# A change to a kernel

A Trainium2 kernel in raw Bass. Each change is traced through the code before it is run; then its result is given, and at the end why.

## The inputs

From the reference program:

~~~python
D_MODEL = 1024
BATCH = 1
SEQ = 512
DEPTH = 1
N_MIXERS = 3
NORM_EPS = 1e-6
RW_HEAD = 64
RW_HEADS = D_MODEL // RW_HEAD
RW_WIDTH = RW_HEADS * RW_HEAD
RW_DECAY_RANK = 64
RW_AAA_RANK = 64
RW_VRES_RANK = 32
RW_GN_EPS = 64e-5
SSD_EXPAND = 2
SSD_WIDTH = SSD_EXPAND * D_MODEL
SSD_HEAD = 64
SSD_HEADS = SSD_WIDTH // SSD_HEAD
SSD_GROUPS = 8
SSD_STATE = 128
SSD_CONV = 4
SSD_CHUNK = 128
SSD_CONV_DIM = SSD_WIDTH + 2 * SSD_GROUPS * SSD_STATE
SB_HEAD = 64
SB_HEADS = D_MODEL // SB_HEAD
SB_WIDTH = SB_HEADS * SB_HEAD
SB_BLOCK = 128
SB_SCALE = 1.0 / math.sqrt(SB_HEAD)
CTX_LEN = 256
GRID_W = 64
F_WIDTH = D_MODEL // 2
F_GROUPS = 4
F_GROUP_DIM = F_WIDTH // F_GROUPS
HEAD_DIM = 64
NA_WIDTH = D_MODEL - F_WIDTH
NA_HEADS = NA_WIDTH // HEAD_DIM
MIX_WIDTH = F_WIDTH + NA_WIDTH
IN_COLS = 2 * F_WIDTH + 4 * NA_WIDTH
WIN_ROWS_MAX = 8
WIN_COLS = 16
EPS = 1e-6
NEG_INF = -1e30
_drawn_inputs = setup_inputs
def setup_inputs(seed=0):
    out = dict(first_inputs(seed))
    for name, value in second_inputs(seed + 1).items():
        if name != "x":
            out[name + "_2"] = value
    return out
def setup_inputs(seed=0):
    import zlib
    import numpy as np
    out = dict(_drawn_inputs(seed))
    spreads = {}
    factors = {'l0_w_up': 5.234,
     'l0_k_k': 3.035,
     'l0_gn_b': 8.0,
     'norm_g_2': 7.303,
     'b_ada_2': 3.648,
     'q_norm_g_2': 8.0,
     'k_norm_g_2': 8.0,
     'rel_bias_2': 46.808}
    for name, (base, spread) in spreads.items():
        noise = np.random.default_rng([zlib.crc32(name.encode()), seed]).standard_normal(out[name].shape)
        drawn = base * np.exp(spread * noise) if base else spread * noise
        out[name] = __import__('jax').numpy.asarray(drawn.astype(out[name].dtype))
    for name, factor in factors.items():
        out[name] = (out[name] * factor).astype(out[name].dtype)
    return out
~~~

## The kernel

This version passes the check below. Parts that the changes do not touch are left out, as marked.

~~~python
import math
from contextlib import ExitStack
import numpy as np
import concourse.bass as bass
from concourse import mybir
T, D, P = 512, 1024, 128
KT, NT = D // P, T // P
PAIRS, HEADS, HD = 8, 16, 64
BLK = 16
LEVELS = 3
BATCHES, UNITS = 4, 16
GROUPS = NT * 4
# ... lines 13 to 20 left out
CONST = {}
# ... lines 22 to 27 left out
VEC = {n: KT * i for i, n in enumerate(
    ["norm", "mu_r", "mu_w", "mu_k", "mu_v", "mu_a", "mu_g", "w0", "a0", "k_k", "k_a", "r_k", "gn_w", "gn_b",
     "c", "c_ctx", "norm2", "b_shift", "b_scale",
     "b_gate"])}
VEC["q_gain"] = KT * len(VEC)
VEC["k_gain"] = VEC["q_gain"] + 1
VEC_W = VEC["k_gain"] + 1
def shape_constants():
# ... lines 36 to 39 left out
    def put(name, a):
        at, w = CONST[name]
        c[:, at:at + w] = a
    put("ident", np.eye(P, dtype=f))
# ... lines 44 to 46 left out
    for l in range(LEVELS):
        b = BLK << l
# ... lines 49 to 52 left out
    put("blocks", (i // BLK == j // BLK).astype(f))
# ... lines 54 to 62 left out
    order = np.array([r * GW + col for col in range(GW) for r in range(GH)])
    w = 2 * np.pi * ((order[:, None] * order[None, :]) % T) / T
    return c, np.cos(w).astype(f), (-np.sin(w)).astype(f), np.concatenate(near, 1)
def rwkv_then_grid_block(nc, x, vecs, consts, cos_t, nsin_t, near, w_in, w_up, a_up, w_out,
                         ctx_x, w_ada, w_in2, w_four, rel_bias, w_out2, out, lt_dram, inv_dram):
    f32 = mybir.dt.float32
    ALU, ACT, AX = mybir.AluOpType, mybir.ActivationFunctionType, mybir.AxisListType
    MUL, ADD, SUB, MAX = ALU.mult, ALU.add, ALU.subtract, ALU.max
    stack = ExitStack()
# ... lines 72 to 78 stand in the diff
            def __init__(self, at, end):
                self.at, self.end = at, end
            def take(self, width, parts=P):
                at = self.at
                self.at += width
                assert self.at <= self.end, (self.at, self.end)
                return arena[0:parts, at:at + width]
# ... lines 86 to 93 stand in the diff
            return CON[:, at:at + w]
# ... lines 95 to 107 stand in the diff
        F = small(32).rearrange("p (c j) -> p c j", j=4)
        BON = small(64)
        RKB = small(16).rearrange("p (c h) -> p c h", h=2)
        MID = small(12)
        GST = small(64 * 3)
        SILC = small(16).rearrange("p (c k) -> p c k", k=2)
        SILT = small(32)
        MODS = small(48).rearrange("p (c k) -> p c k", k=2)
        GSC = small(16).rearrange("p (c k) -> p c k", k=2)
# ... lines 117 to 122 stand in the diff
        roomA = Room(base, END)
        AR = roomA.take(8192).rearrange("p (s c t) -> p s c t", s=2, c=KT)
        KB = roomA.take(4096).rearrange("p (c t) -> p c t", c=KT)
        AB = roomA.take(4096).rearrange("p (c t) -> p c t", c=KT)
# ... lines 127 to 130 left out
        b0 = roomA.at
        DX = roomA.take(4096).rearrange("p (c t) -> p c t", c=KT)
        XI = [roomA.take(4096).rearrange("p (c t) -> p c t", c=KT) for _ in range(2)]
        b1 = roomA.at
# ... lines 135 to 145 left out
        LTB = arena[:, xi0 + 3072:xi0 + 3328].rearrange("p (a b) -> p a b", a=BLK)
        XO = arena[:, xi0 + 3328:xi0 + 3840].rearrange("p (s a b) -> p s a b", s=2, a=BLK)
        XTMP = arena[:, xi0 + 3840:xi0 + 4096]
        SQ = arena[:, xi0 + 3072:xi0 + 4096]
        GM = [arena[:, at:at + 2048].rearrange("p (u n) -> p u n", u=4) for at in (b0, b0 + 2048, xi1)]
        XS = arena[:, xi1 + 2048:xi1 + 4096].rearrange("p (g u s n) -> p g u s n", g=2, u=4, s=2)
        roomB2 = Room(b1, END)
# ... lines 153 to 156 left out
        RH = roomB2.take(256).rearrange("p (q n) -> p q n", q=2)
        SA = roomB2.take(256).rearrange("p (q n) -> p q n", q=2)
        ST = roomB2.take(1024).rearrange("p (c n) -> p c n", c=PAIRS)
        STMP = roomB2.take(256).rearrange("p (q n) -> p q n", q=2)
# ... lines 161 to 167 stand in the diff
        xn_flat = dlo.take(4096)
        XN = xn_flat.rearrange("p (t n) -> p t n", t=NT)
        UC = xn_flat.rearrange("p (t s n) -> p t s n", t=NT, s=2)
        OUTB = [xn_flat[:, 512 * i:512 * i + 512].rearrange("p (j n) -> p j n", j=2) for i in range(4)]
        xr_at = dlo.at
# ... lines 173 to 184 left out
        dhi = Room(b0 + 4096, END)
# ... lines 186 to 189 left out
        pr = dhi.at
# ... lines 191 to 195 left out
        datt = Room(pr, END)
# ... lines 197 to 199 left out
        bank_full = [sem(f"bank_full{b}") for b in range(8)]
        bank_free = [sem(f"bank_free{b}") for b in range(8)]
        weights_here = [sem(f"weights_here{s}") for s in range(3)]
        consts_here, x_here, ups_here, x_again, ctx_here, rel_here, wx_here = [
            sem(n) for n in ("consts_here", "x_here", "ups_here", "x_again", "ctx_here", "rel_here", "wx_here")]
        out_stored = [sem(f"out_stored{i}") for i in range(4)]
        act_steps, dve_steps, pool_steps = sem("act_steps"), sem("dve_steps"), sem("pool_steps")
        act_phase, dve_phase, pool_phase = sem("act_phase"), sem("dve_phase"), sem("pool_phase")
        x_squared, x_scaled, mixed = sem("x_squared"), sem("x_scaled"), sem("mixed")
        k_scaled, k_squared, k_root, kk_done = sem("k_scaled"), sem("k_squared"), sem("k_root"), sem("kk_done")
        csum_ready, decays_ready, a_ready, kmod_ready, rk_ready, kappa_ready, bonus_done = [
            sem(n) for n in ("csum_ready", "decays_ready", "a_ready", "kmod_ready", "rk_ready", "kappa_ready",
                             "bonus_done")]
        vectors_ready, gate_tanh, c_tanh = [sem(n) for n in ("vectors_ready", "gate_tanh", "c_tanh")]
        y_zeroed, ab_ready, inverted, expanded = [sem(n) for n in ("y_zeroed", "ab_ready", "inverted", "expanded")]
        lt_copied, lt_back, inv_out = sem("lt_copied"), sem("lt_back"), sem("inv_out")
# ... lines 216 to 221 stand in the diff
            [sem(f"{n}{h}") for h in range(2)] for n in
            ("rhs_ready", "rhs_copied", "sa_ready", "sa_copied", "ys_ready", "s_updated", "y_copied")]
        centred, gn_squared, gn_sums, gn_root, y_normed, bv_ready, y_gated = [
            sem(n) for n in ("centred", "gn_squared", "gn_sums", "gn_root", "y_normed", "bv_ready", "y_gated")]
        n2_root, cn_root, cn_ready, xn_ready, mods_ready, pads_ready, gdiag_ready = [
            sem(n) for n in ("n2_root", "cn_root", "cn_ready", "xn_ready", "mods_ready", "pads_ready", "gdiag_ready")]
        qk_squared, qk_root, qk_done = sem("qk_squared"), sem("qk_root"), sem("qk_done")
        gate2_tanh, bm_ready, masked, out_ready = [sem(n) for n in ("gate2_tanh", "bm_ready", "masked", "out_ready")]
# ... lines 230 to 242 left out
        class Steps:
            def __init__(self, eng, s):
                self.eng, self.s, self.n = eng, s, 0
            def did(self, ins):
                ins.then_inc(self.s, 1)
                self.n += 1
            def wait(self):
                self.eng.wait_ge(self.s, self.n)
            def own(self, ins):
                self.did(ins)
                self.wait()
        where, uses = {}, [0] * 8
        block_key = {}
        def arrived(eng, key):
            b, n = where[key]
            eng.wait_ge(bank_full[b], n)
            return banks[b]
        def free(ins, key):
            ins.then_inc(bank_free[where[key][0]], 1)
# ... lines 262 to 264 left out
        def others_done(eng, n, mine):
            for s in (act_phase, dve_phase, pool_phase):
                if s is not mine:
                    eng.wait_ge(s, n)
        def halves(ap, b, s):
            v = ap.rearrange("p (m s b) -> p m s b", s=2, b=b)
            return v[:, :, s, :]
        def halves2(ap, b, s):
            v = ap.rearrange("p u (m s b) -> p u m s b", s=2, b=b)
            return v[:, :, :, s, :]
# ... lines 275 to 278 left out
        def _(pe):
            mm = nc.tensor.matmul
            taken = [0]
            def weights():
                n = taken[0]
                taken[0] += 1
                pe.wait_ge(weights_here[n % 3], 16 * (n // 3 + 1))
                return block_view(n)
            def out_bank(key, b):
                if uses[b]:
                    pe.wait_ge(bank_free[b], uses[b])
                uses[b] += 1
                where[key] = (b, uses[b])
                return banks[b]
# ... lines 293 to 296 left out
            def full(ins, key):
                ins.then_inc(bank_full[where[key][0]], 1)
                block_key[taken[0] - 1] = key
            def accumulate(o, lhs, rhs, n=KT):
                for k in range(n):
                    last = mm(o, lhs(k), rhs(k), start=(k == 0), stop=(k == n - 1))
                return last
# ... lines 304 to 317 left out
            for m, name in ((2, "k"), (3, "r")):
                pe.wait_ge(mixed, KT * (m + 1))
                for nb in range(4):
                    w = weights()
                    for h in range(2):
# ... lines 323 to 326 left out
                        if m == 3:
# ... lines 328 to 330 left out
                            ins.then_inc(bank_full[where["kss", c][0]], 1)
# ... lines 332 to 345 left out
            def first_l(c):
                pe.wait_ge(ab_ready, c + 1)
                for h in range(2):
                    o = next_bank(("lt", c, h))
                    lo = HD * h
                    for j in range(NT):
                        at = slice(j * P, (j + 1) * P)
                        last = mm(o[:, at], AB[lo:lo + HD, c, at], AR[lo:lo + HD, 0, c, at], start=True, stop=True,
                                  skip_group_check=True)
                    last.then_inc(bank_full[where["lt", c, h][0]], 1)
            for c in range(KT):
                for s, name in ((0, "w"), (1, "a")):
                    o = next_bank((name, c))
                    mm(o[:, :], UPS[:, s, c * P:(c + 1) * P], LOW[:, s, :], start=True, stop=True)\
                        .then_inc(bank_full[where[name, c][0]], 1)
                w = weights()
                pe.wait_ge(mixed, KT * (5 if c < 4 else 6))
                for h in range(2):
                    if c < 4:
                        o = next_bank(("v", c, h))
                        for i in range(2):
                            t = 2 * h + i
                            last = accumulate(o[:, i * 256:(i + 1) * 256], lambda k: XI[0][:, k, t * P:(t + 1) * P],
                                              lambda k: w[:, k, :])
                        full(last, ("v", c, h))
                    else:
                        cc = 2 * (c - 4) + h
                        o = next_bank(("g", cc))
                        full(accumulate(o[:, :], lambda k: w[:, k, h * P:(h + 1) * P], lambda k: XI[1][:, k, :]),
# ... lines 375 to 387 left out
            def gram_bank(key):
                b = 4 + gram_n[0] % 2
                gram_n[0] += 1
                return out_bank(key, b)
            def gram(g, u):
# ... lines 393 to 395 left out
                at = slice(j * P, (j + 1) * P)
                mm(o[:, 0:256], AB[lo:lo + HD, c, at], AR[lo:lo + HD, :, c, at], start=True, stop=True,
                   skip_group_check=True)
                mm(o[:, 256:512], KB[lo:lo + HD, c, at], AR[lo:lo + HD, :, c, at], start=True, stop=True,
                   skip_group_check=True).then_inc(bank_full[where["gram", g, u][0]], 1)
            def turned(g):
                j, cc = divmod(g, 4)
                o = gram_bank(("turn", g))
                for q in range(2):
                    for s, src in enumerate((AB, KB)):
                        last = nc.tensor.transpose(o[:, (2 * q + s) * P:(2 * q + s + 1) * P],
                                                   src[:, 2 * cc + q, j * P:(j + 1) * P], ident)
                last.then_inc(bank_full[where["turn", g][0]], 1)
            def off_product(g, l, hf):
                n = LEVELS * g + l
                if l == 0:
                    pe.wait_ge(expanded, g + 1)
                if n:
                    pe.wait_ge(x_added[hf], n)
                for i in range(2):
# ... lines 416 to 430 stand in the diff
                    last = mm(o[:, HD:P], y, halves(xt, BLK << l, 1), start=True, stop=True, skip_group_check=True)
                last.then_inc(x_grown[hf], 1)
            def scan_rhs(g, q):
                j, cc = divmod(g, 4)
                c = 2 * cc + q
                o = banks[6 + q][:, 0:P]
                if g:
                    pe.wait_ge(y_copied[q], g)
                    pe.wait_ge(s_updated[q], min(g, GROUPS - 4))
                for i in range(2):
                    stored(pe, ("gram", g, 2 * q + i))
                if j:
                    mm(o, AR[:, 0, c, j * P:(j + 1) * P], ST[:, c, :], start=True, stop=False, skip_group_check=True)
                for i in range(2):
                    last = mm(o[:, i * HD:(i + 1) * HD], GM[g % 3][:, 2 * q + i, 2 * P:3 * P],
                              V[:, j, c * P + i * HD:c * P + (i + 1) * HD], start=(j == 0 and i == 0), stop=(i == 1),
                              skip_group_check=True)
                last.then_inc(rhs_ready[q], 1)
            def scan_sa(g, q):
                pe.wait_ge(rhs_copied[q], g + 1)
                pe.wait_ge(x_added[q], LEVELS * (g + 1))
                for i in range(2):
                    last = mm(banks[6 + q][:, P + i * HD:P + (i + 1) * HD], XS[:, g % 2, 2 * q + i, 1, :],
                              RH[:, q, i * HD:(i + 1) * HD], start=True, stop=True, skip_group_check=True)
                last.then_inc(sa_ready[q], 1)
            def scan_out(g, q):
# ... lines 457 to 459 left out
                o = banks[6 + q][:, 2 * P:3 * P]
                if j:
                    mm(o, AR[:, 1, c, j * P:(j + 1) * P], ST[:, c, :], start=True, stop=False, skip_group_check=True)
                for i in range(2):
                    gm = GM[g % 3][:, 2 * q + i, :]
                    mm(o[:, i * HD:(i + 1) * HD], gm[:, P:2 * P], SA[:, q, i * HD:(i + 1) * HD],
                       start=(j == 0 and i == 0), stop=False, skip_group_check=True)
                    last = mm(o[:, i * HD:(i + 1) * HD], gm[:, 3 * P:4 * P],
                              V[:, j, c * P + i * HD:c * P + (i + 1) * HD], start=False, stop=(i == 1),
                              skip_group_check=True)
                if j < NT - 1:
                    stored(pe, ("turn", g))
                    s = banks[6 + q][:, 3 * P:4 * P]
                    mm(s, BK[:, g % 3, q, 0:P], SA[:, q, :], start=True, stop=False, skip_group_check=True)
# ... lines 474 to 495 stand in the diff
                    pe.wait_ge(y_normed, j + 1)
                    pe.wait_ge(bv_ready, j + 1)
                name, src = ("yT", YT[j]) if piece % 2 == 0 else ("bT", V[:, j, :])
                o = out_bank((name, j, h), 3)
                for i in range(4):
                    last = nc.tensor.transpose(o[:, i * P:(i + 1) * P], src[:, (4 * h + i) * P:(4 * h + i + 1) * P],
                                               ident)
                last.then_inc(bank_full[3], 1)
# ... lines 504 to 507 left out
            for g in range(GROUPS + 5):
                now, nxt, old = g < GROUPS, g + 1 < GROUPS, 0 < g <= GROUPS
                mod = g - 1 if 1 <= g < 9 else g - GROUPS + 7 if g > GROUPS else None
                turning = g >= 8 and g % 4 == 0
                for l in range(LEVELS):
# ... lines 513 to 516 left out
                        gram(g + 1, l)
                    if old and l == 0:
                        scan_rhs(g - 1, 0)
                        scan_rhs(g - 1, 1)
                    if old and l == 1:
# ... lines 522 to 529 stand in the diff
                    if old and l == 0:
                        scan_sa(g - 1, 0)
                        scan_sa(g - 1, 1)
                    if nxt and l == 1:
                        gram(g + 1, 3)
                    if nxt and l == 2:
                        turned(g + 1)
                    if turning:
# ... lines 538 to 543 stand in the diff
                    for j in range(3):
                        pe.wait_ge(y_gated, 2 * (j + 1))
                    pe.wait_ge(wx_here, 16)
                pe.wait_ge(y_gated, 2 * (t + 1))
                for h in range(2):
                    o = next_bank(("o", t, h))
                    for i in range(2):
                        last = accumulate(o[:, i * 256:(i + 1) * 256], lambda k: YG[t][:, k, :],
                                          lambda k: wo[2 * h + i][:, k, :])
                    last.then_inc(bank_full[where["o", t, h][0]], 1)
            def turn_x1(t):
                pe.wait_ge(xn_ready, t + 1)
                for h in range(2):
                    o = next_bank(("xT", t, h))
                    for i in range(4):
                        last = nc.tensor.transpose(o[:, i * P:(i + 1) * P], XN[:, t, (4 * h + i) * P:(4 * h + i + 1) * P],
                                                   ident)
                    last.then_inc(bank_full[where["xT", t, h][0]], 1)
            project_y(0)
            pe.wait_ge(cn_ready, 2)
            for h in range(4):
                o = next_bank(("cT", h))
                for i in range(2):
                    for t in range(2):
                        c = 2 * h + i
                        last = nc.tensor.transpose(o[:, i * 256 + t * P:i * 256 + (t + 1) * P],
                                                   CX[:, t, c * P:(c + 1) * P], ident)
                last.then_inc(bank_full[where["cT", h][0]], 1)
# ... lines 572 to 575 left out
            for n in range(3):
                block_key[taken[0] - 3 + n] = ("o", 3, 1)
# ... lines 578 to 586 left out
            def head_norm(i):
# ... lines 588 to 590 left out
                mm(o[:, 0:n], heads1, DTMP[i % 2][:, 0:n], start=True, stop=True)\
                    .then_inc(bank_full[where["ss", i][0]], 1)
# ... lines 593 to 633 left out
            for t in range(NT):
                for gp in range(2):
# ... lines 636 to 641 left out
                    last.then_inc(bank_full[where["uc", t, gp][0]], 1)
# ... lines 643 to 658 left out
            for h in range(2):
# ... lines 660 to 662 left out
                full_ins.then_inc(bank_full[where["gx", h][0]], 1)
            def scores(n):
# ... lines 665 to 668 left out
                mm(o[:, 0:WIN], q, KTP[lo:lo + HD, h // 2, qt * P:qt * P + WIN], start=True, stop=True,
                   skip_group_check=True)
                mm(o[:, WIN:WIN + CTX], q, CK[lo:lo + HD, h // 2, :], start=True, stop=True, skip_group_check=True)\
                    .then_inc(bank_full[n % 2], 1)
            def turn_probs(n):
# ... lines 674 to 677 left out
                last.then_inc(bank_full[2 + n % 2], 1)
            def take_values(n):
# ... lines 680 to 686 left out
                last.then_inc(bank_full[4], 1) if h == NAH - 1 else last.then_inc(pv_done, 1)
            def turn_out(qt):
# ... lines 689 to 692 left out
                last.then_inc(bank_full[5], 1)
# ... lines 694 to 721 left out
        def _(sp):
# ... lines 723 to 725 left out
            sp.dma_start(VECS, vecs).then_inc(consts_here, 16)
            for n, (src, k, w) in enumerate(stream):
                if n >= 3:
                    key = block_key[n - 3]
                    if isinstance(key, int):
                        sp.wait_ge(mods_block, key)
# ... lines 732 to 737 left out
                if n == 28:
                    sp.wait_ge(ys_ready[0], GROUPS)
                    sp.wait_ge(ys_ready[1], GROUPS)
# ... lines 741 to 759 left out
        def _(act):
# ... lines 761 to 771 left out
            A(SILT[:, 0:16], VECS[:, VEC["c"]:VEC["c"] + 16], ACT.Tanh, scale=0.5).then_inc(c_tanh, 1)
# ... lines 773 to 852 left out
            A(CST[:, 0:1], CST[:, 4:5], ACT.Copy).then_inc(act_phase, 1)
# ... lines 854 to 859 left out
            def copy_turned(g):
                free(A(BK[:, g % 3, :, :], arrived(act, ("turn", g)).rearrange("p (q n) -> p q n", q=2), ACT.Copy),
                     ("turn", g))
            def copy_rhs(g, q):
                act.wait_ge(rhs_ready[q], g + 1)
                A(RH[:, q, :], banks[6 + q][:, 0:P], ACT.Copy).then_inc(rhs_copied[q], 1)
            def copy_sa(g, q):
                act.wait_ge(sa_ready[q], g + 1)
                A(SA[:, q, :], banks[6 + q][:, P:2 * P], ACT.Copy).then_inc(sa_copied[q], 1)
            def copy_y(g, q):
# ... lines 870 to 874 left out
                A(YT[j][:, c * P:(c + 1) * P], banks[6 + q][:, 2 * P:3 * P], ACT.Copy).then_inc(y_copied[q], 1)
            def take_y(j, h):
# ... lines 877 to 881 left out
                free(ins, ("yT", j, h))
            copy_turned(0)
            for g in range(GROUPS + 5):
                nxt, old = g + 1 < GROUPS, 0 < g <= GROUPS
                turning = g >= 8 and g % 4 == 0
# ... lines 887 to 892 stand in the diff
                    take_y(g // 4 - 2, 0)
                if old:
                    for q in range(2):
                        copy_y(g - 1, q)
# ... lines 897 to 923 left out
            def take_x1(t):
                for h in range(2):
                    o = arrived(act, ("xT", t, h))
                    for i in range(4):
                        c = 4 * h + i
                        dst = XNP[:, c, HD:HD + T].rearrange("p (col r) -> p r col", r=GH)[:, 2 * t:2 * t + 2, :]
                        ins = A(dst, o[:, i * P:(i + 1) * P].rearrange("p (r col) -> p r col", r=2), ACT.Identity,
                                bias=MODS[:, c, 0:1], scale=GSC[:, c, 0:1])
                    free(ins, ("xT", t, h))
            act.wait_ge(mods_ready, 1)
            square_x1(0)
            for h in range(4):
                o = arrived(act, ("cT", h))
                for i in range(2):
                    c = 2 * h + i
                    ins = A(CNT[:, c, :], o[:, i * 256:(i + 1) * 256], ACT.Identity, bias=MODS[:, c, 1:2],
# ... lines 940 to 947 left out
            def root(i):
# ... lines 949 to 953 left out
                free(A(DROOT[i % 2][:, 0:n], o[:, 0:n], ACT.Sqrt, bias=eps64 if q else eps,
# ... lines 955 to 964 left out
            for nb in range(2):
                for b4 in range(4):
                    o = arrived(act, ("vv", nb, b4)).rearrange("p (i n) -> p i n", i=2)
                    w = 2 if b4 < 3 else 1
                    free(A(VP[:, 2 * b4:2 * b4 + w, nb * 256:(nb + 1) * 256], o[:, 0:w, :], ACT.Copy), ("vv", nb, b4))
            for c in range(4):
                free(A(UT[:, c, :], arrived(act, ("f", c))[:, :], ACT.Copy), ("f", c))
            for c in range(8):
                A(GATE[:, c, :], arrived(act, ("g2", c))[:, :], ACT.Tanh, scale=0.5).then_inc(gate2_tanh, 1)
            for t in range(NT):
                for gp in range(2):
                    o = arrived(act, ("uc", t, gp)).rearrange("p (g s n) -> p g s n", g=2, s=2)
                    dst = UC[:, t, :, gp * 256:(gp + 1) * 256].rearrange("p s (g n) -> p g s n", g=2)
                    free(A(dst, o, ACT.Copy), ("uc", t, gp))
            for g in range(4):
                free(A(YF[:, g, :], arrived(act, ("yf", g))[:, :], ACT.Copy), ("yf", g))
            for n in range(NT * NAH):
# ... lines 982 to 984 left out
                free(A(PB[n % 3][:, WIN:512], banks[n % 2][:, WIN:512], ACT.Exp, bias=nm,
                       accum_out=SUMS[:, 40 + n:41 + n]), ("s", n))
        @block.vector
        def _(dve):
            TT, TS, STT = nc.vector.tensor_tensor, nc.vector.tensor_scalar, nc.vector.scalar_tensor_tensor
            own = Steps(dve, dve_steps)
# ... lines 991 to 997 stand in the diff
            dve.wait_ge(x_squared, 1)
            own.own(nc.vector.reciprocal(rstd, rstd))
            dve.wait_ge(x_here, 16)
            for t in range(NT):
                TS(V[:, t, :], V[:, t, :], rstd[:, t:t + 1], None, MUL).then_inc(x_scaled, 1)
            dve.wait_ge(c_tanh, 1)
            own.own(TS(SILT[:, 16:32], SILT[:, 0:16], 0.5, 0.5, MUL, ADD))
            own.did(TT(SILC.rearrange("p c k -> p k c"), SILT[:, 16:32].rearrange("p (k c) -> p k c", k=2),
                       VECS[:, VEC["c"]:VEC["c"] + 16].rearrange("p (k c) -> p k c", k=2), MUL))
            for c in range(KT):
                stored(dve, ("hT", c))
                own.did(TT(DX[:, c, :], HT[:, c, 0:T], HT[:, c, 1:T + 1], SUB))
            own.wait()
            def mix(m):
                if m >= 2:
                    arrived(dve, last_of_mix[m - 2])
                for c in range(KT):
                    STT(XI[m % 2][:, c, :], DX[:, c, :], vec("mu_" + "wakrvg"[m], c), HT[:, c, 1:T + 1], MUL, ADD)\
# ... lines 1016 to 1018 left out
            for c in range(KT):
                stored(dve, ("k", c))
                TS(AR[:, 0, c, :], KB[:, c, :], vec("k_k", c), None, MUL).then_inc(k_scaled, 1)
            mix(4)
            for c in range(KT):
                stored(dve, ("kss", c))
                own.own(TS(ROOT[c % 2], ROOT[c % 2], 1e-12, None, MAX))
                own.own(nc.vector.reciprocal(ROOT[c % 2], ROOT[c % 2]))
                TT(AR[:, 0, c, :], AR[:, 0, c, :], ROOT[c % 2], MUL).then_inc(kk_done, 1)
            mix(5)
            def gate(cc):
                dve.wait_ge(gate_tanh, cc + 1)
                free(STT(GT[:, cc, :], SQ2[cc % 2], 1.0, arrived(dve, ("g", cc))[:, :], ADD, MUL), ("g", cc))
            def solve(q):
# ... lines 1033 to 1035 left out
                own.did(nc.vector.memset(XO[:, 0].rearrange("p a b -> p (a b)")[:, 0:BLK * BLK:BLK + 1], 1.0))
                dve.wait_ge(lt_back, 16 * (q + 1))
                own.wait()
                for i in range(1, BLK):
                    tmp = XTMP[:, 0:i * i].rearrange("p (k j) -> p k j", k=i)
                    own.own(TT(tmp, XO[:, 0, 0:i, 0:i].rearrange("p j k -> p k j"),
                               LTB[:, 0:i, i].unsqueeze(1).broadcast_to([P, i, i]), MUL))
                    own.own(nc.vector.tensor_reduce(XO[:, 0, i, 0:i], tmp, AX.X, ADD))
# ... lines 1044 to 1046 left out
            for c in range(KT):
                stored(dve, ("w", c))
                own.own(TS(SIGW, SIGW, 0.5, 0.5, MUL, ADD))
                for j in range(4):
                    at = slice(j * P, (j + 1) * P)
                    own.did(nc.vector.tensor_tensor_scan(CSUM[:, at], con("ones"), SIGW[:, at], 0.0, MUL, ADD))
# ... lines 1053 to 1057 left out
                TT(csum, csum, MID[:, 0:4].unsqueeze(2).broadcast_to([P, 4, P]), SUB).then_inc(csum_ready, 1)
                stored(dve, ("a", c))
                TS(AB[:, c, :], AB[:, c, :], 0.5, 0.5, MUL, ADD).then_inc(a_ready, 1)
                dve.wait_ge(a_ready, c + 1)
                dve.wait_ge(kmod_ready, c + 1)
                own.own(TT(AB[:, c, :], AB[:, c, :], AR[:, 0, c, :], MUL))
                dve.wait_ge(decays_ready, c + 1)
                own.did(TT(AB[:, c, :], AB[:, c, :], E2, MUL))
                a4 = AR[:, 0, c, :].rearrange("p (j t) -> p j t", j=4)
                own.did(STT(a4, a4, -1.0, E1[:, :, 0:P], MUL, MUL))
                own.did(TT(F[:, c, 0:3], E1[:, 0:3, P], MID[:, 5:8], MUL))
                dve.wait_ge(rk_ready, c + 1)
                r4 = AR[:, 1, c, :].rearrange("p (j t) -> p j t", j=4)
                TT(r4, r4, E1[:, :, 1:P + 1], MUL).then_inc(ab_ready, 1)
# ... lines 1072 to 1076 left out
            free(nc.vector.tensor_copy(BON, arrived(dve, "bonus")[:, 0:64]), "bonus")
            nc.vector.tensor_copy(CST[:, 1:2], CST[:, 5:6]).then_inc(dve_phase, 1)
            others_done(dve, 1, dve_phase)
            def mask_gram(g, u):
                o = arrived(dve, ("gram", g, u)).rearrange("p (s n) -> p s n", s=2)
                free(TT(GM[g % 3][:, u, :].rearrange("p (s n) -> p s n", s=2), o,
                        gram_mask.unsqueeze(1).broadcast_to([P, 2, 2 * P]), MUL), ("gram", g, u))
            def mask_z(g, l, hf):
# ... lines 1085 to 1091 stand in the diff
                dve.wait_ge(x_grown[hf], LEVELS * g + l + 1)
                b = BLK << l
                for w in range(0 if l < LEVELS - 1 else 1, 2):
                    x = halves2(XS[:, g % 2, 2 * hf:2 * hf + 2, w, :], b, w)
                    ins = TT(x, x, corner(hf, w).rearrange("p u (m b) -> p u m b", b=b), ADD)
                ins.then_inc(x_added[hf], 1)
            def update(g, q):
# ... lines 1099 to 1103 left out
                s = banks[6 + q][:, 3 * P:4 * P]
                if j == 0:
                    STT(ST[:, c, :], s, F[:, c, j:j + 1], heads1, MUL, MUL).then_inc(s_updated[q], 1)
                else:
                    own.own(STT(STMP[:, q, :], s, F[:, c, j:j + 1], heads1, MUL, MUL))
                    STT(ST[:, c, :], ST[:, c, :], F[:, c, j:j + 1], STMP[:, q, :], MUL, ADD).then_inc(s_updated[q], 1)
# ... lines 1110 to 1113 left out
            def centre(j):
                for q in range(2):
                    dve.wait_ge(y_copied[q], 4 * (j + 1))
                own.own(nc.vector.tensor_reduce(stat(0, j), heads_of(YT[j]), AX.X, ADD))
                own.own(TS(stat(0, j), stat(0, j), 1.0 / HD, None, MUL))
                TT(heads_of(YT[j]), heads_of(YT[j]), bc(stat(0, j)), SUB).then_inc(centred, 1)
            def finish_y(j, h):
# ... lines 1121 to 1123 left out
                free(TT(y, y, o.rearrange("p (c n) -> p c n", c=4), ADD), ("bT", j, h))
# ... lines 1125 to 1129 left out
            for g in range(GROUPS + 5):
                now, nxt, old = g < GROUPS, g + 1 < GROUPS, 0 < g <= GROUPS
                turning = g >= 8 and g % 4 == 0
                for l in range(LEVELS):
# ... lines 1134 to 1141 left out
                    if old and l == 1:
# ... lines 1143 to 1147 left out
                    if old and l == 2:
# ... lines 1149 to 1154 left out
                if g >= 6 and g % 4 == 2:
                    dve.wait_ge(gn_squared, j + 1)
                    nc.vector.tensor_reduce(stat(1, j), heads_of(SQ), AX.X, ADD).then_inc(gn_sums, 1)
                if g >= 7 and g % 4 == 3:
                    dve.wait_ge(gn_root, j + 1)
                    own.own(nc.vector.reciprocal(stat(2, j), stat(2, j)))
                    TT(heads_of(YT[j]), heads_of(YT[j]), bc(stat(2, j)), MUL).then_inc(y_normed, 1)
                if g == 0:
# ... lines 1163 to 1169 stand in the diff
                .then_inc(mods_ready, 1)
            dve.wait_ge(cn_root, 1)
            own.own(nc.vector.reciprocal(SUMS[:, 2:4], SUMS[:, 2:4]))
            for t in range(2):
                TS(CX[:, t, :], CX[:, t, :], SUMS[:, 2 + t:3 + t], None, MUL).then_inc(cn_ready, 1)
            dve.wait_ge(x_again, 16)
            def make_x1(t):
                for h in range(2):
                    at = slice(512 * h, 512 * h + 512)
                    free(TT(X1[:, t, at], arrived(dve, ("o", t, h))[:, :], XR[:, t, at], ADD), ("o", t, h))
            def norm_x1(t):
                dve.wait_ge(n2_root, t + 1)
                own.own(nc.vector.reciprocal(rstd[:, t:t + 1], rstd[:, t:t + 1]))
                TS(XN[:, t, :], X1[:, t, :], rstd[:, t:t + 1], None, MUL).then_inc(xn_ready, 1)
# ... lines 1184 to 1191 left out
            def scale_heads(i):
# ... lines 1193 to 1197 left out
                TT(head_dst(i), head_dst(i), r, MUL).then_inc(qk_done, 1)
            for i, key in enumerate(ITEMS):
                n = CTX if key[0] == "ck" else T
                dve.wait_ge(qk_squared, i + 1)
                g = VECS[:, VEC["q_gain"]:VEC["q_gain"] + 1] if key[0] == "q" else \
                    VECS[:, VEC["k_gain"]:VEC["k_gain"] + 1]
                free(TS(head_dst(i), arrived(dve, key)[:, 0:n], g, None, MUL), key)
# ... lines 1205 to 1207 left out
            for c in range(8):
                dve.wait_ge(gate2_tanh, c + 1)
                free(STT(GATE[:, c, :], GATE[:, c, :], 1.0, arrived(dve, ("g2", c))[:, :], ADD, MUL), ("g2", c))
            arrived(dve, ("yf", 3))
            for h in range(2):
                TT(GDIAG[h].rearrange("p (c n) -> p c n", c=4), ident.unsqueeze(1).broadcast_to([P, 4, P]),
                   MODS[:, 16 + 4 * h:20 + 4 * h, 0:1].broadcast_to([P, 4, P]), MUL).then_inc(gdiag_ready, 1)
            for n in range(4):
                stored(dve, ("g2", n))
                o = arrived(dve, ("fo", n)).rearrange("p (col r) -> p col r", r=GH)
# ... lines 1218 to 1221 left out
            def mask_scores(n):
# ... lines 1223 to 1234 left out
                TS(MXN2[:, n % 4:n % 4 + 1], m2, -1.0, None, MUL).then_inc(masked, 1)
# ... lines 1236 to 1281 left out
        def _(pool):
            TT, TS = nc.gpsimd.tensor_tensor, nc.gpsimd.tensor_scalar
            own = Steps(pool, pool_steps)
            pool.wait_ge(vectors_ready, 1)
            for c in range(KT):
                pool.wait_ge(a_ready, c + 1)
                TS(KMOD, AB[:, c, :], vec("k_a", c), NKA[:, c:c + 1], MUL, ADD).then_inc(kmod_ready, 1)
# ... lines 1289 to 1294 left out
                TT(RKT, KB[:, c, :], AR[:, 1, c, :], MUL).then_inc(rk_ready, 1)
                pool.wait_ge(decays_ready, c + 1)
                pool.wait_ge(rk_ready, c + 1)
                TT(KB[:, c, :], KB[:, c, :], E2, MUL).then_inc(kappa_ready, 1)
            pool.wait_ge(kappa_ready, KT)
            TT(CST[:, 3:4], CST[:, 6:7], CST[:, 6:7], ADD).then_inc(pool_phase, 1)
# ... lines 1301 to 1315 left out
            def bonus_v(j):
# ... lines 1317 to 1319 left out
                TT(v, v, BON[:, 16 * j:16 * j + 16].unsqueeze(2).broadcast_to([P, HEADS, HD]), MUL).then_inc(bv_ready, 1)
# ... lines 1321 to 1340 left out
            for i in range(8):
                nb, th = divmod(i, 2)
                stored(pool, ("z", nb, th))
                at = slice(nb * 256, (nb + 1) * 256)
                TT(OUTB[i % 4], OUTB[i % 4], X1[:, 2 * th:2 * th + 2, at], ADD).then_inc(out_ready, 1)
# ... lines 1346 to 1378 left out
~~~

## The check

Each version is built for the chip and then run in the instruction-level simulator with its race detector on. The run must end, and the outputs must be finite and agree with the reference within bounds. A version can fail by a data race, a semaphore race, a deadlock, NaN or inf, wrong values, a read of memory that it has not written, or a refusal by the build. The simulator fills memory that was never written with NaN and refuses most reads of bytes that still belong to an earlier tile.

## Change 1, to the kernel above

~~~diff
--- before.py
+++ after.py
@@ -72,7 +72,7 @@
     with stack:
         def sem(name):
             return stack.enter_context(nc.semaphore(name))
-        END = 53207
+        END, SMALL_W = 53207, 612
         arena = stack.enter_context(nc.sbuf_tensor("arena", [P, END], f32))
         banks = [stack.enter_context(nc.psum_tensor(f"bank{b}", [P, 512], f32)) for b in range(8)]
         class Room:
@@ -86,8 +86,8 @@
         fixed = Room(0, END)
         CON = fixed.take(CONST_W)
         VECS = fixed.take(VEC_W)
-        HVEC = fixed.take(VEC_W)
-        SMALL = fixed.take(700)
+        MROW = fixed.take(256, 2)
+        SMALL = fixed.take(SMALL_W)
         WR = [fixed.take(2048) for _ in range(3)]
         def con(name):
             at, w = CONST[name]
@@ -95,13 +95,14 @@
         def vec(name, c, n=1):
             return VECS[:, VEC[name] + c:VEC[name] + c + n]
         def half_vec(name, c, n=1):
-            return HVEC[:, VEC[name] + c:VEC[name] + c + n]
+            at = {"w0": 0, "a0": KT}[name] + c
+            return HVEC[:, at:at + n]
         ident, heads1, gram_mask = con("ident"), con("heads"), con("gram")
-        sm = Room(0, 700)
+        sm = Room(0, SMALL_W)
         def small(w):
             at = sm.at
             sm.at += w
-            assert sm.at <= 700
+            assert sm.at <= SMALL_W
             return SMALL[:, at:at + w]
         rstd = small(4)
         ssq = small(4)
@@ -117,6 +118,7 @@
         CST = small(8)
         MXN = small(32)
         SUMS = small(80)
+        HVEC = small(2 * KT)
         NKA = small(KT)
         MXN2 = small(4)
         base = fixed.at
@@ -161,7 +163,7 @@
         YL_ = roomB2.take(LEVELS * 512)
         YL = YL_.rearrange("p (l u n) -> p l u n", l=LEVELS, u=4)
         def corner(hf, w):
-            return banks[hf][:, P:3 * P].rearrange("p (u w n) -> p u w n", u=2, w=2)[:, :, w, :]
+            return banks[hf][:, 2 * P:4 * P].rearrange("p (u w n) -> p u w n", u=2, w=2)[:, :, w, :]
         dlo = Room(base, base + 16384)
         XNP = dlo.take(KT * PADT).rearrange("p (c t) -> p c t", c=KT)
         MIX = XNP[:, :, 0:T]
@@ -216,6 +218,7 @@
         lt_out = [sem(f"lt_out{i}") for i in range(2)]
         inv_back = [sem(f"inv_back{q}") for q in range(BATCHES)]
         mods_block, pv_done = sem("mods_block"), sem("pv_done")
+        mods_copied = sem("mods_copied")
         z_ready, y_ready, x_grown, x_added = [[sem(f"{n}{h}") for h in range(2)] for n in
                                               ("z_ready", "y_ready", "x_grown", "x_added")]
         rhs_ready, rhs_copied, sa_ready, sa_copied, ys_ready, s_updated, y_copied = [
@@ -416,15 +419,15 @@
                     u = 2 * hf + i
                     if l == 0:
                         stored(pe, ("gram", g, u))
-                    last = mm(banks[hf][:, i * HD:(i + 1) * HD], GM[g % 3][:, u, 0:P],
-                              halves(XS[:, g % 2, u, 0, :], BLK << l, 0), start=True, stop=True, skip_group_check=True)
+                    last = mm(banks[hf][:, i * P:(i + 1) * P], GM[g % 3][:, u, 0:P], XS[:, g % 2, u, 0, :],
+                              start=True, stop=True, skip_group_check=True)
                 last.then_inc(z_ready[hf], 1)
             def grow(g, l, hf):
                 pe.wait_ge(y_ready[hf], LEVELS * g + l + 1)
                 for i in range(2):
                     u = 2 * hf + i
                     xt = XS[:, g % 2, u, 1, :]
-                    o = banks[hf][:, P + i * P:2 * P + i * P]
+                    o = banks[hf][:, (2 + i) * P:(3 + i) * P]
                     y = YL[:, l, u, :]
                     if l < LEVELS - 1:
                         mm(o[:, 0:HD], xt, halves(y, BLK << l, 0), start=True, stop=True, skip_group_check=True)
@@ -474,22 +477,20 @@
                     last = mm(s, BK[:, g % 3, q, P:2 * P], V[:, j, c * P:(c + 1) * P], start=False, stop=True,
                               skip_group_check=True)
                 last.then_inc(ys_ready[q], 1)
-            mod_w = [None]
-            def modulation(n, h):
-                if h == 0:
-                    mod_w[0] = weights()
-                    if n == 0:
-                        out_bank("mods", 2)
-                w = mod_w[0]
-                col = 4 * n + 2 * h
-                for k in range(KT):
-                    last = mm(banks[2][:, col:col + 2], w[:, k, h * P:(h + 1) * P], SILC[:, k, :],
-                              start=(k == 0), stop=(k == KT - 1), skip_group_check=True)
-                if h == 1 and n < 11:
-                    last.then_inc(mods_block, 1)
-                    block_key[taken[0] - 1] = n + 1
-                elif h == 1:
-                    full(last, "mods")
+            def modulation(n):
+                w = weights()
+                if n == 0:
+                    out_bank("mods", 2)
+                last = accumulate(banks[2][0:2, 0:256], lambda k: SILC[:, k, :], lambda k: w[:, k, :])
+                last.then_inc(mods_block, 1)
+                block_key[taken[0] - 1] = n + 1
+            def turn_mods(n):
+                pe.wait_ge(mods_copied, n + 1)
+                for h in range(2):
+                    at = 256 + 4 * n + 2 * h
+                    last = nc.tensor.transpose(banks[2][:, at:at + 2], MROW[:, h * P:(h + 1) * P], ident[0:2, 0:2])
+                if n == 11:
+                    last.then_inc(bank_full[2], 1)
             def turn_y(j, piece):
                 h = piece // 2
                 if piece == 0:
@@ -522,8 +523,10 @@
                         scan_out(g - 1, 0)
                     if old and l == 2:
                         scan_out(g - 1, 1)
-                    if mod is not None and l < 2:
-                        modulation(mod, l)
+                    if mod is not None and l == 0:
+                        if mod:
+                            turn_mods(mod - 1)
+                        modulation(mod)
                     if now:
                         grow(g, l, 0)
                         grow(g, l, 1)
@@ -538,6 +541,7 @@
                         turn_y(g // 4 - 2, l)
                 if turning:
                     turn_y(g // 4 - 2, 3)
+            turn_mods(11)
             wo = [weights(), weights(), weights(), WX]
             def project_y(t):
                 if t == 0:
@@ -887,6 +891,10 @@
                 if old:
                     for q in range(2):
                         copy_rhs(g - 1, q)
+                mod = g - 1 if 1 <= g < 9 else g - GROUPS + 7 if g > GROUPS else None
+                if mod is not None:
+                    act.wait_ge(mods_block, mod + 1)
+                    A(MROW, banks[2][0:2, 0:256], ACT.Copy).then_inc(mods_copied, 1)
                     for q in range(2):
                         copy_sa(g - 1, q)
                 if turning:
@@ -991,7 +999,7 @@
             own.did(nc.vector.memset(CST, 0.0))
             own.did(nc.vector.memset(HT[:, :, 0:1], 0.0))
             dve.wait_ge(consts_here, 32)
-            own.did(TS(HVEC, VECS, 0.5, None, MUL))
+            own.did(TS(HVEC, VECS[:, VEC["w0"]:VEC["w0"] + 2 * KT], 0.5, None, MUL))
             own.did(TS(NKA, VECS[:, VEC["k_a"]:VEC["k_a"] + KT], -1.0, 1.0, MUL, ADD))
             TT(RKB, VECS[:, VEC["r_k"]:VEC["r_k"] + KT].unsqueeze(2).broadcast_to([P, KT, 2]),
                heads1[:, 0:P:HD].unsqueeze(1).broadcast_to([P, KT, 2]), MUL).then_inc(vectors_ready, 1)
@@ -1085,7 +1093,7 @@
                 dve.wait_ge(z_ready[hf], LEVELS * g + l + 1)
                 b = BLK << l
                 m = con("level")[:, l * HD:(l + 1) * HD].rearrange("p (m b) -> p m b", b=b)
-                z = banks[hf][:, 0:P].rearrange("p (u m b) -> p u m b", u=2, b=b)
+                z = halves2(banks[hf][:, 0:2 * P].rearrange("p (u n) -> p u n", u=2), b, 0)
                 TT(halves2(YL[:, l, 2 * hf:2 * hf + 2, :], b, 0), z, m.unsqueeze(1).broadcast_to([P, 2, HD // b, b]),
                    MUL).then_inc(y_ready[hf], 1)
             def add_x(g, l, hf):
@@ -1163,7 +1171,7 @@
                     solve(BATCHES - 1)
             o = arrived(dve, "mods")
             b2 = VECS[:, VEC["b_shift"]:VEC["b_shift"] + 24].unsqueeze(2).broadcast_to([P, 24, 2])
-            free(TT(MODS, o[:, 0:48].rearrange("p (c k) -> p c k", k=2), b2, ADD), "mods")
+            free(TT(MODS, o[:, 256:304].rearrange("p (c k) -> p c k", k=2), b2, ADD), "mods")
             stored(dve, "mods")
             own.own(TS(GSC, MODS[:, 8:16, :], 1.0, None, ADD))
             TT(GSC, GSC, VECS[:, VEC["norm2"]:VEC["norm2"] + 8].unsqueeze(2).broadcast_to([P, 8, 2]), MUL)\
~~~

### Trace

1. Hunks in order.
- `END, SMALL_W = 53207, 612`: END is unchanged, and SMALL shrinks from 700.
- HVEC's VEC_W columns at the front are replaced by `MROW = fixed.take(256, 2)`.
- `half_vec` is re-indexed for w0 and a0. HVEC becomes `small(2 * KT)`.
- `corner` moves to columns 256:512 of banks 0 and 1.
- New semaphore `mods_copied`.
- `off_product` writes a full 128-column product per unit into columns 0:256. `grow` writes at `(2 + i) * P`.
- `modulation(n)` puts a 2x256 row in bank 2. `turn_mods(n)` transposes MROW into columns 256+.
- The PE loop calls both at l == 0, and `turn_mods(11)` follows the loop.
- The ACT loop gains the mod wait and the MROW copy, between the `copy_rhs` loop and the `copy_sa` loop.
- DVE: HVEC is scaled from 16 columns, `z` is read through `halves2`, and MODS comes from columns 256:304.

2. Small space. rstd 4, ssq 4, F 32, BON 64, RKB 16, MID 12, GST 192 make 324. SILC 16, SILT 32, MODS 48, GSC 16 make 436. CST 8, MXN 32, SUMS 80, HVEC 16, NKA 8, MXN2 4 make 584. That is within 612. For `fixed`: VEC has 20 names, so VEC_W = 160 + 2 = 162. The change is 256 - 162 + 612 - 700 = +6 columns, or 24 bytes. CONST_W and several takes are left out, so whether the last Room still ends by 53207 cannot be formed from the printed lines.

3. HVEC. w0 is index 7 and a0 index 8, so `VECS[:, VEC["w0"]:VEC["w0"] + 2 * KT]` is exactly w0 followed by a0, which matches offsets 0 and KT. HVEC is assigned after `half_vec` is defined, but the name is resolved only at the call. The calls are in left-out lines; another vector name there would raise a KeyError, and none is printed.

4. Banks 0 and 1. Do z and the corner overlap? z takes i*128 to (i+1)*128 for i = 0, 1, which is 0:256. grow takes 256:384 and 384:512, and `corner` reads 2P:4P as (u w n) with n = 64, agreeing with `o[:, 0:HD]` and `o[:, HD:P]`. The full product for l = 0, b = 16 has 128 columns. `halves2(..., b, 0)` selects m = 4 blocks of 16, shape [P,2,4,16], and the mask is [P,2,64/16,16]. At l = 2, b = 64, m = 1: [P,2,1,64], also equal. The kept columns are those the old `halves(..., 0)` product produced. Both XS halves are now read, after `expanded` and `x_added[hf]`, and DVE's next write to XS waits on `x_grown`, which PE increments after the product. That order holds.

5. Modulation product. lhsT is `SILC[:, k, :]`, [128, 2], rhs is [128, 256], and the output is partitions 0:2 of bank 2. One bank, legal. start=True on k = 0 clears bits over the bank in quadrant 0 but not data, as the Trainium skill's PSUM page says, so transposed values at 256+ survive, and nothing accumulates onto them later. The transpose has input [2,128] with identity [2,2] and gives [128,2] at 256 + 4n + 2h; for n = 11, h = 1 that is 302:304. This fits the 256:304 read, in the same (block, half, k) order as before.

6. Can PE overwrite the row while ACT copies it? For mod = 1, `turn_mods(0)` waits `mods_copied` >= 1 before `modulation(1)` writes. Can ACT overwrite MROW while PE transposes? ACT's copy 1 waits `mods_block` >= 2, from `modulation(1)`, issued after `turn_mods(0)`; matmuls complete in program order. Both directions are ordered, and so is bank 2 between the engines. The final DVE read comes after `bank_full[2]` from `turn_mods(11)`.

7. Does sp still get its keys? `block_key` is n + 1 up to 12, and `mods_block` now reaches 12 since every modulation increments it. No missing increment there.

8. ACT loop, by indentation. After the hunk:
`if mod is not None:` at the loop level, then `act.wait_ge(mods_block, mod + 1)`, then `A(MROW, ...)`, and at the same deeper level the context lines `for q in range(2):` / `copy_sa(g - 1, q)`. Formerly those two lines hung under `if old:`. They are now in the body of `if mod is not None:`. Is that the same set of g?
- old is 0 < g <= 16, so g = 1..16.
- mod is not None for g = 1..8 and for g > 16, so g = 17..20 (range(21)).
For g = 1..8 both hold, and `copy_sa(0..7)` runs as before. For g = 9..16 mod is None and `copy_sa(8..15)` is never issued. For g = 17..20 `copy_sa(16..19)` is issued although no such group exists.

9. First trip g = 1: ACT does copy_rhs(0), waits mods_block >= 1, copies MROW, then copy_sa(0). PE issues scan_rhs(0) and modulation(0) at l == 0, then grow and scan_sa(0). Progress is possible. At g = 8: mod = 7, copy_sa(7), `sa_copied[q]` = 8.

10. Trip g = 9: PE does scan_sa(8, q), raising `sa_ready` to 9. Nobody copies bank columns P:2P to `SA[:, q, :]`, so `sa_copied` stays 8. `scan_out(8, 0)` reads SA; its opening waits (lines 457 to 459) are left out, so a wait on `sa_copied` >= 9 is likely there but not printed. If it is there, PE stops at g = 9.

11. Does the run end if that wait is absent? At g = 17, ACT issues `copy_sa(16, 0)`, whose first line is `act.wait_ge(sa_ready[q], g + 1)` with g = 16: `sa_ready[0]` >= 17. The only increment printed is in `scan_sa`, called under `old`, so for g = 1..16: total 16. The wait can never be met. ACT stops, copy 9 (`mods_copied` = 10) never comes, and PE's `turn_mods(9)` waits for it. So a hang follows from printed lines alone.

12. Weighing. The layout change in banks 0 and 1 and the modulation handshake hold. The 6-column growth cannot be closed and leaves a small chance of a build refusal. The stale SA read would only come first if scan_out had no wait. The certain fault is the swallowed `copy_sa` loop: the forecast is a deadlock, most likely with PE at group 8's scan_out, otherwise with ACT at `sa_ready` >= 17.

Verdict before the run: it deadlocks (chance of passing: 2 in 100).

### Result

The version deadlocked.

~~~text
DeadlockException: Deadlock detected!
simulate(): machine quiescent with 52 timeline(s) still parked — deadlock:
  core 0 I-1791: parked on SemWait { wait: SyncWait { sync_type: semaphore, id: 183, ant_name: Some("sa_copied0"), wait_mode: sem_ge_imm, wait_value: Some(9), wait_reg: None }, receive_overhead_ns: 29 }
  core 0 I-4055: parked on SemWait { wait: SyncWait { sync_type: semaphore, id: 166, ant_name: Some("mods_block"), wait_mode: sem_ge_imm, wait_value: Some(9), wait_reg: None }, receive_overhead_ns: 0 }
  core 0 I-4660: parked on SemWait { wait: SyncWait { sync_type: semaphore, id: 185, ant_name: Some("ys_ready0"), wait_mode: sem_ge_imm, wait_value: Some(9), wait_reg: None }, receive_overhead_ns: 4 }
[cut]
~~~

## Trying a fix

Steps 8 to 11 found this fault: `sa_copied0` is parked at 9, and `mods_block`, also parked at 9, follows from it, like `ys_ready0` at 9. The printed message is cut. A repair must issue `copy_sa` for every `old` trip, so its own `if old:` is restored.

~~~diff
--- before.py
+++ after.py
@@ -896,4 +896,5 @@
                     act.wait_ge(mods_block, mod + 1)
                     A(MROW, banks[2][0:2, 0:256], ACT.Copy).then_inc(mods_copied, 1)
+                if old:
                     for q in range(2):
                         copy_sa(g - 1, q)
~~~

`copy_sa` again runs for g = 1..16, matching the 16 increments of `sa_ready` per half, and never for g = 17..20. The `MROW` copy still precedes it, as `modulation` precedes `scan_sa` on PE, so no wait cycle appears. Trips 9 to 20 were hidden so far: the later `mods_copied` handshakes, the `MODS` values and left-out users of the moved spaces could still fail, but the counts close at 12 copies. Chance of passing: 90 in 100.

The patched version passed the check.

The run confirms that the patched version finishes with agreeing outputs in the check; it was not run on a chip. The patch cures the fault: `copy_sa` is issued for g = 1..16 again. It gives up nothing of the change, adds no wait that the kernel before the change lacked, and leaves the `MROW` copy under `mod`. No other printed place needs mending. The hunks passed together, so none is proven alone.

## Why change 1 failed

A `wait_ge` ends only when enough increments have arrived, so for each wait on `sa_copied` enough copies must run, and none of them may itself depend on what follows that wait. The rule comes from the code. Before the change, `copy_rhs` and `copy_sa` stood under the same `if old:`, the condition under which PE issues `scan_sa` and `scan_out`. A chip would hang too, since the Trainium skill's page on debugging hangs names unsatisfiable semaphore waits as a usual cause.

The trace in hindsight. The trace reached the real cause. Step 8 decided it with "They are now in the body of `if mod is not None:`", and steps 9 and 10 gave the matching count.

Step 10 rested on the left-out opening of `scan_out`, and the message settles that a wait for 9 exists. Step 11's other hang, ACT at `sa_ready` >= 17, was conditional and did not come first.

The patched version, which differs from the failing one only by `if old:`, settles the doubts of steps 2 and 3: the 6 extra columns fit, and `half_vec` meets no other name. It also passes with the layouts of steps 4 to 6 for banks 0, 1 and 2. The trace named no second fault, and the run showed none.

To carry over. When a block with its own `if` is inserted in the middle of a conditional body, list which following lines now hang under the new condition, and count their semaphore increments over every trip of the loop against the waits that remain.
